# A change to a kernel

A Trainium2 kernel in raw Bass. Each change is traced through the code before it is run; then its result is given, and at the end why.

## The inputs

From the reference program:

~~~python
D_MODEL = 1024
BATCH = 1
SEQ = 1024
DEPTH = 1
N_MEM = 256
MEM_HEADS = 4
MEM_HEAD_DIM = D_MODEL // MEM_HEADS
HEAD_DIM = 64
SWA_HEADS = D_MODEL // HEAD_DIM
SWA_KV_HEADS = 4
WINDOW = 128
BLOCK = 128
REL_BUCKETS = 32
REL_MAX_DIST = 128
CONV_WIDTH = D_MODEL
CONV_K = 3
D_FF = 2816
EPS = 1e-6
NEG_INF = -1e30
POS_PAD = 1 << 30
Q_WIDTH = SWA_HEADS * HEAD_DIM
KV_WIDTH = SWA_KV_HEADS * HEAD_DIM
IN_WIDTHS = (Q_WIDTH, KV_WIDTH, KV_WIDTH, CONV_WIDTH, CONV_WIDTH, CONV_WIDTH, D_MODEL, D_MODEL)
IN_WIDTH = Q_WIDTH + 2 * KV_WIDTH + 3 * CONV_WIDTH + 2 * D_MODEL
kernel_name = "hybrid_gated_swa_shortconv_macaron"
_drawn_inputs = setup_inputs
def setup_inputs(seed: int = 0) -> dict:
    key = jax.random.key(seed)
    ks = jax.random.split(key, 24)
    f32 = jnp.float32
    def dense(k, shape, fan_in):
        return jax.random.normal(k, shape, f32) * (fan_in ** -0.5)
    def gain(k, shape):
        return 1.0 + 0.05 * jax.random.normal(k, shape, f32)
    L = DEPTH
    x = jax.random.normal(ks[0], (BATCH, SEQ, D_MODEL), f32)
    mem = jax.random.normal(ks[1], (BATCH, N_MEM, D_MODEL), f32)
    offsets = jax.random.randint(ks[2], (BATCH, 1), 0, 1024, dtype=jnp.int32)
    positions = offsets + jnp.arange(SEQ, dtype=jnp.int32)[None, :]
    return {
        "x": x,
        "mem": mem,
        "positions": positions,
        "rel_bias": 0.5 * jax.random.normal(ks[3], (REL_BUCKETS, SWA_HEADS), f32),
        "ffn1_norm": gain(ks[4], (L, D_MODEL)),
        "ffn1_w_gu": dense(ks[5], (L, D_MODEL, 2 * D_FF), D_MODEL),
        "ffn1_w_down": dense(ks[6], (L, D_FF, D_MODEL), D_FF),
        "mix_norm": gain(ks[7], (L, D_MODEL)),
        "w_in": dense(ks[8], (L, D_MODEL, IN_WIDTH), D_MODEL),
        "sinks": 0.5 * jax.random.normal(ks[9], (L, SWA_HEADS), f32),
        "conv_w": dense(ks[10], (L, CONV_K, CONV_WIDTH), CONV_K),
        "w_out": dense(ks[11], (L, D_MODEL, D_MODEL), D_MODEL),
        "xattn_norm": gain(ks[12], (L, D_MODEL)),
        "mem_norm": gain(ks[13], (L, D_MODEL)),
        "xattn_wq": dense(ks[14], (L, D_MODEL, D_MODEL), D_MODEL),
        "xattn_wkv": dense(ks[15], (L, D_MODEL, 2 * D_MODEL), D_MODEL),
        "xattn_wo": dense(ks[16], (L, D_MODEL, D_MODEL), D_MODEL),
        "ffn2_norm": gain(ks[17], (L, D_MODEL)),
        "ffn2_w_gu": dense(ks[18], (L, D_MODEL, 2 * D_FF), D_MODEL),
        "ffn2_w_down": dense(ks[19], (L, D_FF, D_MODEL), D_FF),
        "final_norm": gain(ks[20], (D_MODEL,)),
    }
def setup_inputs(seed=0):
    import zlib
    import numpy as np
    out = dict(_drawn_inputs(seed))
    spreads = {}
    factors = {'sinks': 8.0, 'xattn_norm': 8.0, 'mem_norm': 8.0, 'ffn2_norm': 3.254}
    for name, (base, spread) in spreads.items():
        noise = np.random.default_rng([zlib.crc32(name.encode()), seed]).standard_normal(out[name].shape)
        drawn = base * np.exp(spread * noise) if base else spread * noise
        out[name] = __import__('jax').numpy.asarray(drawn.astype(out[name].dtype))
    for name, factor in factors.items():
        out[name] = (out[name] * factor).astype(out[name].dtype)
    return out
~~~

## The kernel

This version passes the check below. Parts that the changes do not touch are left out, as marked.

~~~python
from contextlib import ExitStack
import numpy as np
import concourse.bass as bass
from concourse import mybir
F32, F32R, I32 = mybir.dt.float32, mybir.dt.float32r, mybir.dt.int32
ALU, ACT, AX = mybir.AluOpType, mybir.ActivationFunctionType, mybir.AxisListType
P = 128
D, S, F, M = 1024, 1024, 2816, 256
HALF = 512
DT, FT, NB = D // P, F // P, S // P
HEADS, KVH, HD = 16, 4, 64
MEM_HEADS, MHD = 4, 256
BUCKETS, MAX_DIST, WINDOW = 32, 128, 128
EPS, NEG_INF = 1e-6, -1e30
RUN = 384
ROWLEN = HEADS * RUN
REGION = P * ROWLEN + P * 3
POS_PAD = 1 << 30
POS_HIGH = 1 << 16
POS_ROW = P + S
KV_BLOCKS, FFN_BLOCKS, QKV_BLOCKS, CONV_BLOCKS, Q_BLOCKS, O_BLOCKS = 16, 3 * FT, 12, 48, 8, 8
KV0 = 0
# ... lines 23 to 28 left out
BLOCKS = FFN2 + FFN_BLOCKS
# ... lines 30 to 33 left out
CREDIT = 32
LAG = 4
POS_STEPS = 18
def need(eng, sem, n):
    if isinstance(n, int) and n <= 0:
        return
    eng.wait_ge(sem, n + CREDIT)
def stand(eng, passed):
    eng.sem_inc(passed, 1)
def hs(h):
    return slice(h * HALF, (h + 1) * HALF)
def build(nc, xT, memT, weights, gains, conv_w, table, onehot, sinks, positions, out):
    with ExitStack() as ctx:
        def sb(name, shape, dt=F32):
            return ctx.enter_context(nc.sbuf_tensor(name, shape, dt))
        def psum(name, shape):
            return ctx.enter_context(nc.psum_tensor(name, shape, F32))
        def sem(name):
            return ctx.enter_context(nc.semaphore(name))
        def overlay(*groups):
            found, biggest = [], max(groups, key=lambda g: sum(int(np.prod(s[1:])) for _, s, _ in g))
            for g in groups:
                if g is not biggest:
                    with ExitStack() as inner:
                        found += [inner.enter_context(nc.sbuf_tensor(*t)) for t in g]
            found += [ctx.enter_context(nc.sbuf_tensor(*t)) for t in biggest]
            byname = {t.name: t for t in found}
            return [byname[n] for g in groups for n, _, _ in g]
        h = sb("h", [P, 2, DT, S], F32R)
        x, kz, vv, qs, pt = overlay(
            [("x", [P, DT, S], F32)],
            [("kz", [P, 2, 2, 2, 2, P], F32R),
             ("vv", [P, 2, 2, 256], F32R),
             ("qs", [P, 2, DT, P], F32R),
             ("pt", [P, 2, 2, 2, 256], F32R)])
        qkv = sb("qkv", [P, QKV_BLOCKS, S])
        wsp = sb("wsp", [P, 2, 2, 1024], F32R)
        raw = sb("raw", [P, 2, 1024])
        rstd = sb("rstd", [P, S])
        sq = sb("sq", [P, 2, HALF])
        memh, act, gate, up, bias, sc, vst, mrg, cu, cv, kx, vx, qx, sx, px = overlay(
            [("memh", [P, 2, DT, M], F32R)],
            [("act", [P, 2, S], F32R), ("gate", [P, S], F32), ("up", [P, S], F32)],
            [("bias", [P, 4, HALF], F32),
             ("sc", [P, 4, 2, 258], F32),
             ("vst", [P, 2, P], F32)],
            [("mrg", [P, 2, S], F32R), ("cu", [P, S + 2], F32), ("cv", [P, S], F32)],
            [("kx", [P, 2, 2, M], F32R), ("vx", [P, 2, 2, MHD], F32R), ("qx", [P, 2, 2, 2, 256], F32R),
             ("sx", [P, 2, HALF], F32), ("px", [P, 2, 2, 2, 256], F32R)])
        gn = sb("gn", [P, 6, DT])
        cw = sb("cw", [P, DT, 3])
        ident = sb("ident", [P, P])
        ones = sb("ones", [P, P])
        snk = sb("snk", [P, HEADS])
        tab = sb("tab", [BUCKETS + 1, HEADS])
        epst = sb("epst", [P, 1])
        nmx = sb("nmx", [P, 4, 2])
        rs = sb("rs", [P, 4, 2])
        rden = sb("rden", [P, 4, 2])
        hot = qkv[0:BUCKETS + 1, 6, 0:RUN]
        vrow = qkv[0:HEADS, 7, 0:RUN]
        negt = qkv[:, 8, 0:P]
        ipos = qkv[0:1, 5, :].bitcast(I32)
        work = (qkv[0:1, 4, :], qkv[0:1, 11, :])
        fpos = (qkv[0:1, 6, :], qkv[0:1, 7, :])
        fpad = (qkv[0:1, 8, P:2 * P], qkv[0:1, 8, 2 * P:3 * P])
        odd = sb("odd", [1, 4])
        steps = sb("steps", [1, NB])
        flags = sb("flags", [1, 1 + NB], I32)
        mem = qkv[:, 4:6, :].rearrange("p a (b m) -> p (a b) m", m=M)
        kvT = qkv[:, 0:4, :].rearrange("p a (b m) -> p (a b) m", m=M)
        vnat = qkv[:, 9:11, :]
        kmem = qkv[:, 8:10, :].rearrange("p a (b m) -> p (a b) m", m=M)
        vmem = qkv[:, 10:12, :]
        cC, cB, cG, cA = (qkv[:, 8 + n, :] for n in range(4))
        acc = x[:, 0:4, :].rearrange("p a (b k) -> p (a b) k", k=2 * P)
        prod = x[:, 4:8, :].rearrange("p a (b k) -> p (a b) k", k=2 * P)
        krow = bias[:, 0, :].rearrange("p (c k) -> p c k", c=2)
        rel, hit = bias[:, 1, 0:2 * P], bias[:, 1, 2 * P:4 * P]
        bkt, one_of = bias[:, 2, 0:2 * P], bias[:, 2, 2 * P:4 * P]
        qcol = bias[:, 3, 0:2]
        trow = sc[:, 0:2, :, :].rearrange("p a h k -> p (a h k)")
        def square(bi, half, k):
            return sq[:, k % 2, :] if bi == 0 else qkv[:, k, hs(half)]
        psA = psum("psA", [P, 2, HALF])
        psB = psum("psB", [P, 2, HALF])
        psD = psum("psD", [P, 4, HALF])
        def psS(n):
            return psA[:, n % 4, :] if n % 4 < 2 else psB[:, n % 4 - 2, :]
        def psQ(n):
            return psA[:, n % 2, :] if n % 4 != 2 else psB[:, 0, :]
        psV = psB[:, 1, 0:P]
        def psT(n):
            return psD[:, n % 2, :]
        def psO(n):
            return psD[:, 2 + n % 2, :]
        bias_dram = nc.dram_tensor("bias_dram", (NB * REGION,), F32)
        vrow_dram = nc.dram_tensor("vrow_dram", (ROWLEN,), F32)
        kv_dram = nc.dram_tensor("kv_dram", (P, 4, 1024), F32)
        x_dram = nc.dram_tensor("x_dram", (P, DT, S), F32)
        pos_dram = nc.dram_tensor("pos_dram", (2 * POS_ROW,), F32)
        const_in = sem("const_in")
        mem_in = sem("mem_in")
        x_in = sem("x_in")
        out_done = sem("out_done")
        tab_in = sem("tab_in")
        vrow_out = sem("vrow_out")
        bias_made = sem("bias_made")
        pos_in = sem("pos_in")
        pos_halves = sem("pos_halves")
        pos_saved = sem("pos_saved")
        rows_in = sem("rows_in")
        region_out = sem("region_out")
        gen = sem("gen")
        tables_done = sem("tables_done")
        kv_saved, kv_back = sem("kv_saved"), sem("kv_back")
        x_saved, x_back = sem("x_saved"), sem("x_back")
        raw_in = [sem("raw_in0"), sem("raw_in1")]
        bias_in = [sem(f"bias_in{n}") for n in range(4)]
        setup = sem("setup")
        vec_setup = sem("vec_setup")
        vrow_mm, vrow_cp = sem("vrow_mm"), sem("vrow_cp")
        counted = {}
        def csem(name, engine):
            s = sem(name)
            counted.setdefault(engine, []).append(s)
            return s
        w_high = csem("w_high", "pool")
        w_ready = csem("w_ready", "pool")
        half_done = csem("half_done", "pe")
        d_full = csem("d_full", "pe")
        ss_full = csem("ss_full", "pe")
        a_read, b_read = csem("a_read", "dve"), csem("b_read", "dve")
        x_added = csem("x_added", "dve")
        h_high = csem("h_high", "act")
        h_low = csem("h_low", "dve")
        sq_made = csem("sq_made", "act")
        root = csem("root", "act")
        rstd_made = csem("rstd_made", "dve")
        silu_done = csem("silu_done", "act")
        act_mid = csem("act_mid", "dve")
        act_high = csem("act_high", "act")
        act_low = csem("act_low", "dve")
        qs_high, qs_low = csem("qs_high", "act"), csem("qs_low", "pool")
        xq_low = csem("xq_low", "dve")
        kz_high, kz_low = csem("kz_high", "act"), csem("kz_low", "dve")
        vst_made = csem("vst_made", "act")
        v_turned = csem("v_turned", "pe")
        vv_high, vv_low = csem("vv_high", "act"), csem("vv_low", "dve")
        qk_done = csem("qk_done", "pe")
        scored = csem("scored", "dve")
        maxed = csem("maxed", "dve")
        sunk = csem("sunk", "dve")
        exp_done = csem("exp_done", "act")
        inverted = csem("inverted", "dve")
        normed = csem("normed", "pool")
        turned = csem("turned", "pe")
        pt_high, pt_low = csem("pt_high", "act"), csem("pt_low", "dve")
        pv_done = csem("pv_done", "pe")
        o_out = csem("o_out", "act")
        conv_v = csem("conv_v", "dve")
        conv_s = csem("conv_s", "act")
        xo_high, xo_low = csem("xo_high", "act"), csem("xo_low", "dve")
        act_passed, pool_passed = sem("act_passed"), sem("pool_passed")
        m_high, m_low = sem("m_high"), sem("m_low")
        m_sq, m_ss, m_root, m_rstd = sem("m_sq"), sem("m_ss"), sem("m_root"), sem("m_rstd")
        m_turned, m_copied = sem("m_turned"), sem("m_copied")
        outs = sem("outs")
        kxs, kxl = csem("kxs", "act"), csem("kxl", "dve")
        def credits(eng, name):
            for s in counted[name]:
                eng.sem_inc(s, CREDIT)
        def region(r, q0, nq, extra, dims):
            return bass.AP(bias_dram, r * REGION + q0 * ROWLEN + extra, [[ROWLEN, nq], *dims])
        def windows(eng, slot):
            for t in range(-4, 12):
                slot(0, t)
            with eng.Fori(1, NB // 2) as i:
                for t in range(-4, 12):
                    slot(i, t)
            for t in range(12, 12 + 4 + LAG):
                slot(NB // 2 - 1, t)
        def unit(i, t):
            if isinstance(i, int) and not 0 <= 16 * i + t < NB * DT:
                return None
            return 16 * i + t, 2 * i + t // 8, t // 8 % 2, t % 8
        def prepared(i, t, at):
            if t % 4 != at or t >= 12 or (isinstance(i, int) and 16 * i + t < -4):
                return None
            g = t // 4 + 1
            return 4 * i + g, 2 * i + g // 2, g // 2 % 2, g % 2
        block = ctx.enter_context(nc.Block())
        @block.sync
        def _(sp):
            def fetch(n, s):
                sp.dma_start(raw[:, s, :], weights[n, :, :] if isinstance(n, int)
                             else weights[bass.ds(n, 1), :, :].rearrange("a p n -> p (a n)")).then_inc(raw_in[s], 16)
# ... lines 231 to 237 left out
            def bias_unit(r, par, j, u):
                need(sp, scored, u - 3)
                dst = bias[:, j % 4, :].rearrange("p (h s k) -> p h s k", h=2, s=2)
                for half in range(2):
                    slot = 1 - par if half == 0 else par
                    sp.dma_start(dst[:, :, slot, :], region(r, 0, P, 2 * j * RUN + P + half * P, [[RUN, 2], [1, P]])
                                 ).then_inc(bias_in[j % 4], 16)
# ... lines 245 to 258 left out
        def _(pool):
# ... lines 260 to 266 left out
            def split(n, s, i):
                pool.wait_ge(raw_in[s], 16 * (i + 1))
                need(pool, half_done, 2 * n - 2)
                stand(pool, pool_passed)
                pool.tensor_scalar(wsp[:, s, 0, :], raw[:, s, :], 1.0, 0.0, ALU.mult, ALU.add).then_inc(w_high, 1)
                need(pool, w_high, n + 1)
                pool.tensor_tensor(wsp[:, s, 1, :], raw[:, s, :], wsp[:, s, 0, :].bitcast(F32),
                                   ALU.subtract).then_inc(w_ready, 1)
            def normalise(parts, ring, u):
                need(pool, inverted, u + 1)
                stand(pool, pool_passed)
                for hh, part in enumerate(parts):
                    ins = pool.tensor_scalar(part, part, rden[:, ring, hh:hh + 1], 0.0, ALU.mult, ALU.add)
                ins.then_inc(normed, 1)
# ... lines 281 to 283 left out
            THRESHOLDS = STARTS[1:] + [WINDOW]
            HEAD_STEPS = 4 * (BUCKETS + 1)
            BLOCK_STEPS = 8 + 2 * len(THRESHOLDS) + HEAD_STEPS
# ... lines 287 to 289 left out
                def step(ins):
                    nonlocal n
                    n += 1
                    ins.then_inc(gen, 1)
                    pool.wait_ge(gen, base + n)
                    stand(pool, pool_passed)
# ... lines 296 to 344 left out
            def swa_slot(i, t):
                if r := prepared(i, t, 1):
                    g, b, par, pr = r
                    blk = bass.ds(b * P, P)
                    need(pool, qs_high, g + 1)
                    stand(pool, pool_passed)
                    pool.tensor_tensor(qs[:, 1, 4 * pr:4 * pr + 4, :], qkv[:, 4 * pr:4 * pr + 4, blk],
                                       qs[:, 0, 4 * pr:4 * pr + 4, :].bitcast(F32), ALU.subtract).then_inc(qs_low, 1)
                if r := unit(i, t - 1):
                    u, b, par, j = r
                    normalise([sc[:, j % 4, hh, 0:2 * P] for hh in range(2)], j % 4, u)
# ... lines 356 to 368 left out
        def _(pe):
            credits(pe, "pe")
            def three(o, lhs, rhs, start, stop):
                pe.matmul(o, lhs[0], rhs[0], start=start, stop=False)
                pe.matmul(o, lhs[0], rhs[1], start=False, stop=False)
                return pe.matmul(o, lhs[1], rhs[0], start=False, stop=stop)
            def wtile(n, m):
                s = n % 2
                return [wsp[:, s, part, m * P:(m + 1) * P] for part in range(2)]
            def column(n, s, bank, read, use, first=None):
                need(pe, w_ready, n + 1)
                for half in range(2):
                    need(pe, read, 2 * use + half - 1)
                    for k in range(DT):
                        if first is not None:
                            first(half, k)
                        ins = three(bank[:, half, :], wtile(s, k), [h[:, part, k, hs(half)] for part in range(2)],
                                    k == 0, k == DT - 1)
                    ins.then_inc(half_done, 1)
            def rows(n, s, dn, rhs, ready=None):
                need(pe, w_ready, n + 1)
                for r in range(16):
                    half, m = r // 8, r % 8
                    if ready is not None and m == 0:
                        ready(half)
                    need(pe, x_added, 16 * dn + r - 3)
                    ins = three(psD[:, r % 4, :], wtile(s, m), rhs(half), True, True)
                    ins.then_inc(half_done if m == 7 else d_full, 1)
            def boundary(bi):
                def first(half, k):
                    r = 16 * bi + 8 * half + k
                    need(pe, h_low, r + 1)
                    if bi > 0:
                        squares(bi, half, k)
                return first
            def squares(bi, half, k):
                r = 16 * bi + 8 * half + k
                need(pe, sq_made, r + 1)
                pe.matmul((psD if bi == 0 else psB)[:, half, :], ones[:, :], square(bi, half, k), start=(k == 0), stop=(k == DT - 1)
                          ).then_inc(ss_full, 1)
# ... lines 409 to 417 left out
            def kv_block(n, s, bank, read, use):
                need(pe, w_ready, n + 1)
                need(pe, read, use)
                for k in range(DT):
                    ins = three(bank[:, 0, 0:M], wtile(s, k), [memh[:, part, k, :] for part in range(2)],
                                k == 0, k == DT - 1)
                ins.then_inc(half_done, 2)
            def turn_values(t):
                need(pe, (a_read, b_read)[t % 2], (DT + t) // 2 + 1)
                for mt in range(2):
                    n = 2 * t + mt
                    if n >= 2:
                        pe.wait_ge(m_copied, n - 1)
                    pe.transpose(psD[:, 2 + n % 2, 0:P], kvT[:, DT + t, mt * P:(mt + 1) * P], ident[:, :]
                                 ).then_inc(m_turned, 1)
# ... lines 433 to 443 left out
            def use_a(u):
                return u - 4
            def use_b(u):
                return u - 4
            def ffn(n0, a0, b0, d0, bi):
                def act_rhs(half):
                    return [act[:, part, hs(half)] for part in range(2)]
                def act_ready(t):
                    def wait(half):
                        need(pe, act_low, 2 * t + half + 1)
                    return wait
# ... lines 455 to 458 left out
                def body(t, n, s):
                    column(n, s, psA, a_read, use_a(a0) + t)
                    rows(n + 1, s + 1, d0 + t - 1, act_rhs, act_ready(t0 + t - 1))
                    column(n + 2, s, psB, b_read, use_b(b0) + t)
# ... lines 463 to 519 left out
            def mrg_rhs(half):
                return [mrg[:, part, hs(half)] for part in range(2)]
            def mrg_ready(t):
                def wait(half):
                    need(pe, act_low, 2 * (CONV_T + t) + half + 1)
                return wait
            A, B = use_a(CONV_A), use_b(CONV_B)
            def conv_tile(t, n, s, peeled):
                column(n, s, psA, a_read, A + 3 * t)
                column(n + 1, s + 1, psB, b_read, B + 2 * t)
                k = 2
                if not peeled:
                    rows(n + 2, s, CONV_D + t - 1, mrg_rhs, mrg_ready(t - 1))
                    k = 3
                column(n + k, s + k, psA, a_read, A + 3 * t + 1)
                column(n + k + 1, s + k + 1, psB, b_read, B + 2 * t + 1)
                column(n + k + 2, s + k + 2, psA, a_read, A + 3 * t + 2)
            conv_tile(0, CONV0, CONV0, True)
            with pe.Fori(1, DT) as t:
                conv_tile(t, CONV0 - 1 + 6 * t, CONV0 + 5, False)
            rows(Q0 - 1, Q0 - 1, CONV_D + DT - 1, mrg_rhs, mrg_ready(DT - 1))
            need(pe, b_read, 2 * use_b(Q_B))
            column(Q0, 0, psA, a_read, use_a(Q_A), first=boundary(2))
            need(pe, root, 6)
            column(Q0 + 1, 1, psB, b_read, use_b(Q_B))
            with pe.Fori(1, Q_BLOCKS // 2) as i:
                column(Q0 + 2 * i, 0, psA, a_read, use_a(Q_A) + i)
                column(Q0 + 2 * i + 1, 1, psB, b_read, use_b(Q_B) + i)
            need(pe, a_read, 2 * use_a(FFN2_A))
            need(pe, b_read, 2 * use_b(FFN2_B))
            def xattn_head(hd):
                need(pe, x_added, 16 * (O_D + 2 * hd))
                need(pe, kxl, 2 * hd + 2)
                def qk(v):
                    u = 64 + 4 * hd + v
                    need(pe, xq_low, 4 * hd + v + 1)
                    need(pe, scored, u - 3)
                    for qb in range(2):
                        for kt in range(2):
                            ins = three(psS(v)[:, qb * 256:(qb + 1) * 256],
                                        [qx[:, v % 2, part, kt, qb * P:(qb + 1) * P] for part in range(2)],
                                        [kx[:, part, kt, :] for part in range(2)], kt == 0, kt == 1)
                    ins.then_inc(qk_done, 1)
                def turn(v):
                    u = 64 + 4 * hd + v
                    need(pe, normed, u + 1)
                    need(pe, pt_low, u - 1)
                    for mt in range(2):
                        for qb in range(2):
                            ins = pe.transpose(psT(v)[:, mt * 256 + qb * P:mt * 256 + (qb + 1) * P],
                                               sx[:, v % 2, qb * 256 + mt * P:qb * 256 + (mt + 1) * P], ident[:, :])
                    ins.then_inc(turned, 1)
                def pv(v):
                    u = 64 + 4 * hd + v
                    need(pe, pt_low, u + 1)
                    need(pe, xo_low, 4 * hd + v - 1)
                    for dt in range(2):
                        for mt in range(2):
                            ins = three(psO(v)[:, dt * 256:(dt + 1) * 256],
                                        [vx[:, part, mt, dt * P:(dt + 1) * P] for part in range(2)],
                                        [px[:, v % 2, part, mt, :] for part in range(2)], mt == 0, mt == 1)
                    ins.then_inc(pv_done, 1)
                qk(0)
                for v in range(5):
                    if v + 1 < 4:
                        qk(v + 1)
                    if v < 4:
                        turn(v)
                    if v >= 1:
                        pv(v - 1)
                need(pe, xo_low, 4 * hd + 4)
                for kk in range(2):
                    rows(O0 + 2 * hd + kk, kk, O_D + 2 * hd + kk, lambda half: [
                        h[:, part, bass.ds(2 * hd + kk, 1), hs(half)].rearrange("p a s -> p (a s)")
                        for part in range(2)])
            with pe.Fori(0, MEM_HEADS) as hd:
                xattn_head(hd)
            ffn(FFN2, FFN2_A, FFN2_B, FFN2_D, 3)
            need(pe, b_read, 2 * (use_b(FFN2_B) + FT))
            for half in range(2):
                for k in range(DT):
                    squares(4, half, k)
        @block.scalar
        def _(act_e):
            e = act_e
            credits(e, "act")
            e.dma_start(gn[:, :, :], gains).then_inc(const_in, 16)
            e.dma_start(mem, memT).then_inc(mem_in, 16)
            e.dma_start(tab[0:BUCKETS, :], table).then_inc(tab_in, 16)
            e.dma_start(hot, onehot).then_inc(tab_in, 16)
            e.dma_start(cw[:, :, :], conv_w).then_inc(const_in, 16)
            e.dma_start(snk[:, :], bass.AP(sinks.tensor, 0, [[0, P], [1, HEADS]])).then_inc(const_in, 16)
            for k in range(DT):
                e.dma_start(x[:, k, :], xT[:, k, :]).then_inc(x_in, 16)
            e.wait_ge(const_in, 48)
            e.wait_ge(mem_in, 16)
            for k in range(DT):
                e.activation(memh[:, 0, k, :], mem[:, k, :], ACT.Copy, scale=gn[:, 4, k:k + 1]).then_inc(m_high, 1)
                if k >= 2:
                    e.wait_ge(m_ss, k - 1)
                e.activation(sq[:, k % 2, 0:M], mem[:, k, :], ACT.Square).then_inc(m_sq, 1)
            e.wait_ge(m_ss, DT)
            e.wait_ge(vec_setup, 2)
            e.activation(rstd[:, 0:M], psD[:, 1, 0:M], ACT.Sqrt, bias=epst[:, 0:1], scale=1.0 / D).then_inc(m_root, 1)
            def bias_by_distance():
                e.wait_ge(vrow_cp, 1)
                e.dma_start(bass.AP(vrow_dram, 0, [[RUN, HEADS], [1, RUN]]), vrow).then_inc(vrow_out, 16)
            def bias_shifted():
                e.wait_ge(vrow_out, 16)
                e.dma_start(bass.AP(bias_dram, REGION, [[ROWLEN + 1, P], [1, ROWLEN]]),
                            bass.AP(vrow_dram, 0, [[0, P], [1, ROWLEN]])).then_inc(bias_made, 16)
                e.wait_ge(setup, 4)
                for q in range(4):
                    e.dma_start(region(0, 0, P, P + q * 4 * RUN, [[RUN, 4], [1, P]]),
                                negt.rearrange("p (a k) -> p a k", a=1).to_broadcast([P, 4, P])
                                ).then_inc(bias_made, 16)
            def bias_block0():
                e.wait_ge(bias_made, 16 * 5)
                e.dma_start(region(0, 0, P, 2 * P, [[RUN, HEADS], [1, P]]),
                            region(1, 0, P, 2 * P, [[RUN, HEADS], [1, P]])).then_inc(bias_made, 16)
            def high(bi, half, k, gain):
                e.activation(h[:, 0, k, hs(half)], x[:, k, hs(half)], ACT.Copy,
                             scale=gn[:, gain, k:k + 1]).then_inc(h_high, 1)
            def squares(bi, half, k):
                if bi == 0:
                    need(e, ss_full, 8 * half + k - 1)
                e.activation(square(bi, half, k), x[:, k, hs(half)], ACT.Square).then_inc(sq_made, 1)
            def roots(bi):
                for half in range(2):
                    need(e, ss_full, 16 * bi + 8 * (half + 1))
                    e.activation(rstd[:, hs(half)], (psD if bi == 0 else psB)[:, half, :], ACT.Sqrt, bias=epst[:, 0:1],
                                 scale=1.0 / D).then_inc(root, 1)
            def boundary(bi, dn, gain):
                for half in range(2):
                    for k in range(DT):
                        if dn is not None:
                            need(e, x_added, 16 * dn + 8 * half + k + 1)
                        if gain is not None:
                            high(bi, half, k, gain)
                        squares(bi, half, k)
                roots(bi)
            bias_by_distance()
            e.wait_ge(x_in, 16 * DT)
            for half in range(2):
                for k in range(DT):
                    high(0, half, k, 0)
            e.wait_ge(m_ss, DT)
            for half in range(2):
                for k in range(DT):
                    squares(0, half, k)
            need(e, a_read, 8)
            need(e, b_read, 8)
            roots(0)
            e.wait_ge(m_copied, 16)
            e.dma_start(kv_dram[:, 0:2, :], qkv[:, 0:2, :]).then_inc(kv_saved, 16)
            e.dma_start(kv_dram[:, 2:4, :], vnat).then_inc(kv_saved, 16)
            e.dma_start(ipos, positions).then_inc(pos_in, 16)
            bias_shifted()
            def ffn(s0, a0, t0):
                with e.Fori(0, FT) as t:
                    for half in range(2):
                        need(e, a_read, 2 * (a0 - 4 + t) + half + 1)
                        e.activation(gate[:, hs(half)], gate[:, hs(half)], ACT.Silu).then_inc(silu_done, 1)
                    for half in range(2):
                        need(e, act_mid, 2 * (t0 + t) + half + 1)
                        e.activation(act[:, 0, hs(half)], up[:, hs(half)], ACT.Copy).then_inc(act_high, 1)
            ffn(0, FFN1_A, FFN1_T)
            bias_block0()
            e.wait_ge(pos_halves, POS_STEPS)
            for c in range(2):
                e.dma_start(bass.AP(pos_dram, c * POS_ROW, [[P, 1], [1, P]]), fpad[c]).then_inc(pos_saved, 16)
                e.dma_start(bass.AP(pos_dram, c * POS_ROW + P, [[S, 1], [1, S]]), fpos[c]).then_inc(pos_saved, 16)
            e.wait_ge(kv_saved, 32)
            e.wait_ge(pos_saved, 16 * 4)
            boundary(1, FFN1_D + FT - 1, 1)
            need(e, x_added, 16 * CONV_D)
            e.dma_start(x_dram[:, :, :], x[:, :, :]).then_inc(x_saved, 16)
            e.wait_ge(x_saved, 16)
            need(e, h_low, 32)
            e.wait_ge(tables_done, 1)
            need(e, a_read, 2 * 32)
            need(e, b_read, 2 * 32)
            def swa_slot(i, t):
                if r := prepared(i, t, 3):
                    g, b, par, pr = r
                    need(e, v_turned, g + 1)
                    need(e, pv_done, 4 * g - 4)
                    e.activation(vv[:, 0, par, pr * P:(pr + 1) * P], psV, ACT.Copy).then_inc(vv_high, 1)
                if r := unit(i, t):
                    u, b, par, j = r
                    need(e, maxed, u + 1)
                    for hh in range(2):
                        part = sc[:, j % 4, hh, 0:2 * P + 1]
                        ins = e.activation(part, part, ACT.Exp, bias=nmx[:, j % 4, hh:hh + 1],
                                           accum_out=rs[:, j % 4, hh:hh + 1])
                    ins.then_inc(exp_done, 1)
                if r := prepared(i, t, 0):
                    g, b, par, pr = r
                    blk = bass.ds(b * P, P)
                    need(e, qk_done, 4 * g - 4)
                    stand(e, act_passed)
                    e.activation(qs[:, 0, 4 * pr:4 * pr + 4, :], qkv[:, 4 * pr:4 * pr + 4, blk], ACT.Copy
                                 ).then_inc(qs_high, 1)
                    for kh in range(2):
                        own = slice(kh * HD, (kh + 1) * HD)
                        e.activation(kz[own, 0, pr, kh, par, :], qkv[own, 8 + pr, blk], ACT.Copy).then_inc(kz_high, 1)
                    need(e, v_turned, g - 1)
                    stand(e, act_passed)
                    e.activation(vst[:, pr, :], qkv[:, 10 + pr, blk], ACT.Copy).then_inc(vst_made, 1)
                if r := unit(i, t - 2):
                    u, b, par, j = r
                    need(e, turned, u + 1)
                    need(e, pv_done, u - 1)
                    e.activation(pt[:, j % 2, 0, :, :].rearrange("p s k -> p (s k)"), psT(j), ACT.Copy
                                 ).then_inc(pt_high, 1)
                if r := unit(i, t - 4):
                    u, b, par, j = r
                    need(e, pv_done, u + 1)
                    stand(e, act_passed)
                    for hh in range(2):
                        ins = e.activation(qkv[hh * HD:(hh + 1) * HD, j, bass.ds(b * P, P)],
                                           psO(j)[hh * HD:(hh + 1) * HD, hh * P:(hh + 1) * P], ACT.Copy)
                    ins.then_inc(o_out, 1)
            windows(e, swa_slot)
            need(e, pv_done, 64)
            e.dma_start(x[:, :, :], x_dram[:, :, :]).then_inc(x_back, 16)
            def conv_tile(t):
                need(e, conv_v, 12 * t + 2)
                stand(e, act_passed)
                tap = cw[:, bass.ds(t, 1), 0:1].rearrange("p a b -> p (a b)")
                for half in range(2):
                    e.activation(cv[:, hs(half)], cu[:, half * HALF:(half + 1) * HALF], ACT.Copy, scale=tap
                                 ).then_inc(conv_s, 1)
                for half in range(2):
                    need(e, b_read, 2 * (CONV_B - 4 + 2 * t + 1) + half + 1)
                    e.activation(cG[:, hs(half)], cG[:, hs(half)], ACT.Sigmoid).then_inc(conv_s, 1)
                for half in range(2):
                    need(e, a_read, 2 * (CONV_A - 4 + 3 * t + 2) + half + 1)
                    e.activation(cA[:, hs(half)], cA[:, hs(half)], ACT.Sigmoid).then_inc(conv_s, 1)
                for half in range(2):
                    need(e, act_mid, 2 * (CONV_T + t) + half + 1)
# ... lines 761 to 769 left out
            def xattn_head(hd):
# ... lines 771 to 776 left out
                def queries(v):
                    need(e, qk_done, 64 + 4 * hd + v - 1)
                    stand(e, act_passed)
                    e.activation(qx[:, v % 2, 0, :, :], qkv[:, bass.ds(2 * hd, 2), v * 256:(v + 1) * 256], ACT.Copy,
                                 scale=MHD ** -0.5).then_inc(qs_high, 1)
                def exps(v):
                    u = 64 + 4 * hd + v
                    need(e, maxed, u + 1)
                    need(e, turned, u - 1)
                    for qb in range(2):
                        part = sx[:, v % 2, qb * 256:(qb + 1) * 256]
                        ins = e.activation(part, psS(v)[:, qb * 256:(qb + 1) * 256], ACT.Exp,
                                           bias=nmx[:, v, qb:qb + 1], accum_out=rs[:, v, qb:qb + 1])
                    ins.then_inc(exp_done, 1)
                def high(v):
                    u = 64 + 4 * hd + v
                    need(e, turned, u + 1)
                    need(e, pv_done, u - 1)
                    e.activation(px[:, v % 2, 0, :, :].rearrange("p s k -> p (s k)"), psT(v), ACT.Copy
                                 ).then_inc(pt_high, 1)
                def outp(v):
                    need(e, pv_done, 64 + 4 * hd + v + 1)
                    stand(e, act_passed)
                    e.activation(h[:, 0, bass.ds(2 * hd, 2), v * 256:(v + 1) * 256],
                                 psO(v).rearrange("p (d q) -> p d q", d=2), ACT.Copy).then_inc(xo_high, 1)
                queries(0)
                queries(1)
                for v in range(6):
                    if v < 4:
                        exps(v)
                    if v + 2 < 4:
                        queries(v + 2)
                    if 0 <= v - 1 < 4:
                        high(v - 1)
                    if 0 <= v - 2 < 4:
                        outp(v - 2)
            with e.Fori(0, MEM_HEADS) as hd:
                xattn_head(hd)
            boundary(3, O_D + DT - 1, 3)
            ffn(FT, FFN2_A, FFN2_T)
            boundary(4, FFN2_D + FT - 1, None)
            for half in range(2):
                for k in range(0, DT, 4):
                    e.wait_ge(outs, 8 * half + k + 4)
                    e.dma_start(out[:, k:k + 4, hs(half)], qkv[:, k:k + 4, hs(half)]).then_inc(out_done, 16)
            e.wait_ge(out_done, 16 * 4)
        @block.vector
        def _(v_e):
            e = v_e
            credits(e, "dve")
            e.memset(tab[BUCKETS:BUCKETS + 1, :], NEG_INF).then_inc(vec_setup, 1)
            e.memset(epst[:, :], EPS).then_inc(vec_setup, 1)
            e.wait_ge(vrow_mm, 1)
            e.tensor_copy(vrow, psD[0:HEADS, 0, 0:RUN]).then_inc(vrow_cp, 1)
            e.wait_ge(const_in, 48)
            for k in range(DT):
                e.wait_ge(m_high, k + 1)
                e.scalar_tensor_tensor(out=memh[:, 1, k, :], in0=mem[:, k, :], scalar=gn[:, 4, k:k + 1],
                                       in1=memh[:, 0, k, :].bitcast(F32), op0=ALU.mult, op1=ALU.subtract
                                       ).then_inc(m_low, 1)
            e.wait_ge(m_root, 1)
            e.reciprocal(rstd[:, 0:M], rstd[:, 0:M]).then_inc(m_rstd, 1)
            e.wait_ge(m_rstd, 1)
            def low(bi, half, k, gain):
                r = 16 * bi + 8 * half + k
                need(e, h_high, r + 1)
                e.scalar_tensor_tensor(out=h[:, 1, k, hs(half)], in0=x[:, k, hs(half)], scalar=gn[:, gain, k:k + 1],
                                       in1=h[:, 0, k, hs(half)].bitcast(F32), op0=ALU.mult, op1=ALU.subtract
                                       ).then_inc(h_low, 1)
            def rstds(bi):
                for half in range(2):
                    need(e, root, 2 * bi + half + 1)
                    e.reciprocal(rstd[:, hs(half)], rstd[:, hs(half)]).then_inc(rstd_made, 1)
                need(e, rstd_made, 2 * bi + 2)
            def add(n, dn, r, scale):
                half, m = r // 8, r % 8
                if m == 7:
                    need(e, half_done, 2 * n + half + 1)
                else:
                    need(e, d_full, 14 * dn + 7 * half + m + 1)
                need(e, x_added, 16 * dn + r - 15)
                e.scalar_tensor_tensor(out=x[:, m, hs(half)], in0=psD[:, r % 4, :], scalar=scale,
                                       in1=x[:, m, hs(half)], op0=ALU.mult, op1=ALU.add).then_inc(x_added, 1)
            def boundary(bi, n, dn, scale, gain):
                for r in range(17):
                    if r < 16:
                        add(n, dn, r, scale)
                    if r >= 1 and gain is not None:
                        low(bi, (r - 1) // 8, (r - 1) % 8, gain)
                rstds(bi)
            def copy_values(t):
                for mt in range(2):
                    n = 2 * t + mt
                    e.wait_ge(m_turned, n + 1)
                    e.tensor_copy(vnat[:, mt, t * P:(t + 1) * P], psD[:, 2 + n % 2, 0:P]).then_inc(m_copied, 1)
            for n in range(KV_BLOCKS):
                bank, read = ((psA, a_read), (psB, b_read))[n % 2]
                need(e, half_done, 2 * n + 2)
                e.tensor_tensor(kvT[:, n, :], bank[:, 0, 0:M], rstd[:, 0:M], ALU.mult).then_inc(read, 1)
                if n == 0:
                    e.wait_ge(x_in, 16 * DT)
                low(0, n // DT, n % DT, 0)
                if n >= DT + 2:
                    copy_values(n - DT - 2)
            copy_values(DT - 2)
            copy_values(DT - 1)
            rstds(0)
            def look_at_positions():
                steps_done = 0
                e.wait_ge(pos_in, 16)
                e.wait_ge(vrow_out, 16)
                def step(ins):
                    nonlocal steps_done
                    steps_done += 1
                    ins.then_inc(pos_halves, 1)
                    e.wait_ge(pos_halves, steps_done)
                for b in range(NB):
                    ins = e.memset(steps[:, b:b + 1], float(b - 1))
                step(ins)
                step(e.memset(fpad[0], float(POS_PAD // POS_HIGH)))
                step(e.memset(fpad[1], 0.0))
                step(e.tensor_scalar(work[0].bitcast(I32), ipos, 16, None, ALU.arith_shift_right))
                step(e.tensor_scalar(work[1].bitcast(I32), ipos, POS_HIGH - 1, None, ALU.bitwise_and))
                for c in range(2):
                    step(e.tensor_copy(fpos[c], work[c].bitcast(I32)))
                for c in range(2):
                    step(e.tensor_tensor(work[c][:, 1:], fpos[c][:, 1:], fpos[c][:, 0:S - 1], ALU.subtract))
                step(e.scalar_tensor_tensor(out=work[0][:, 1:], in0=work[0][:, 1:], scalar=float(POS_HIGH),
                                            in1=work[1][:, 1:], op0=ALU.mult, op1=ALU.add))
                step(e.tensor_scalar(work[0][:, 1:], work[0][:, 1:], 1.0, None, ALU.not_equal))
                step(e.tensor_reduce(odd[:, 0:1], work[0][:, 1:], AX.X, ALU.max))
                step(e.tensor_scalar(odd[:, 1:2], fpos[0][:, 0:1], float(POS_PAD // POS_HIGH - 1), None, ALU.is_ge))
                step(e.tensor_scalar(odd[:, 2:3], fpos[0][:, 0:1], float(POS_PAD // POS_HIGH), None, ALU.is_le))
                step(e.tensor_tensor(odd[:, 1:2], odd[:, 1:2], odd[:, 2:3], ALU.mult))
                step(e.tensor_tensor(odd[:, 0:1], odd[:, 0:1], odd[:, 1:2], ALU.max))
                step(e.tensor_copy(flags[:, 0:1], odd[:, 0:1]))
                step(e.tensor_scalar(flags[:, 1:], steps[:, :], odd[:, 0:1], 1.0, ALU.mult, ALU.add))
            def ffn(n0, s0, t0, dn0):
                b1 = 2 * ((FFN1_B if n0 == FFN1 else FFN2_B) - 4)
                def gates(t):
                    n = n0 + 3 * t - 1 if not isinstance(t, int) else n0
                    for half in range(2):
                        need(e, half_done, 2 * n + half + 1)
                        e.tensor_tensor(gate[:, hs(half)], psA[:, half, :], rstd[:, hs(half)], ALU.mult
                                        ).then_inc(a_read, 1)
                def ups(t):
                    for half in range(2):
                        need(e, half_done, 2 * (n0 + 3 * t + 1) + half + 1)
                        e.tensor_tensor(up[:, hs(half)], psB[:, half, :], rstd[:, hs(half)], ALU.mult
                                        ).then_inc(b_read, 1)
                        need(e, b_read, b1 + 2 * t + half + 1)
                        need(e, silu_done, 2 * (s0 + t) + half + 1)
                        e.tensor_tensor(up[:, hs(half)], up[:, hs(half)], gate[:, hs(half)], ALU.mult
                                        ).then_inc(act_mid, 1)
                    for half in range(2):
                        need(e, act_high, 2 * (t0 + t) + half + 1)
                        need(e, act_mid, 2 * (t0 + t) + half + 1)
                        e.tensor_tensor(act[:, 1, hs(half)], up[:, hs(half)], act[:, 0, hs(half)].bitcast(F32),
                                        ALU.subtract).then_inc(act_low, 1)
                gates(0)
                ups(0)
                if n0 == FFN1:
                    look_at_positions()
                with e.Fori(1, FT) as t:
                    gates(t)
                    for r in range(16):
                        add(n0 + 3 * t, dn0 + t - 1, r, 0.5)
                    ups(t)
            ffn(FFN1, 0, FFN1_T, FFN1_D)
            boundary(1, QKV0 - 1, FFN1_D + FT - 1, 0.5, 1)
            def project(i, n0, scale=None):
                for par, (bank, read) in enumerate(((psA, a_read), (psB, b_read))):
                    for half in range(2):
                        need(e, half_done, 2 * (n0 + 2 * i + par) + half + 1)
                        dst = qkv[:, bass.ds(2 * i + par, 1), hs(half)].rearrange("p a s -> p (a s)")
                        if scale is None:
                            e.tensor_tensor(dst, bank[:, half, :], rstd[:, hs(half)], ALU.mult).then_inc(read, 1)
                        else:
                            e.scalar_tensor_tensor(out=dst, in0=bank[:, half, :], scalar=scale,
                                                   in1=rstd[:, hs(half)], op0=ALU.mult, op1=ALU.mult).then_inc(read, 1)
            e.wait_ge(kv_saved, 32)
            e.wait_ge(pos_saved, 16 * 4)
            e.wait_ge(bias_made, 16 * 6)
            with e.Fori(0, DT // 2) as i:
                project(i, QKV0, HD ** -0.5)
            with e.Fori(DT // 2, QKV_BLOCKS // 2) as i:
                project(i, QKV0)
            need(e, a_read, 2 * 32)
            need(e, b_read, 2 * 32)
            e.wait_ge(x_saved, 16)
            e.wait_ge(tables_done, 1)
# ... lines 968 to 1015 left out
            def conv_tile(t, peeled):
                v = 12 * t
                A, B = a0 + 3 * t, b0 + 2 * t
                n = CONV0 if peeled else CONV0 - 1 + 6 * t
                k = 2 if peeled else 3
                def scaled(dst, bank, read, n):
                    for half in range(2):
                        need(e, half_done, 2 * n + half + 1)
                        e.tensor_tensor(dst[:, hs(half)], bank[:, half, :], rstd[:, hs(half)], ALU.mult
                                        ).then_inc(read, 1)
# ... lines 1026 to 1085 left out
                def queries(v):
                    need(e, qs_high, 2 * NB + 4 * hd + v + 1)
                    e.scalar_tensor_tensor(out=qx[:, v % 2, 1, :, :],
                                           in0=qkv[:, bass.ds(2 * hd, 2), v * 256:(v + 1) * 256],
                                           scalar=MHD ** -0.5, in1=qx[:, v % 2, 0, :, :].bitcast(F32),
                                           op0=ALU.mult, op1=ALU.subtract).then_inc(xq_low, 1)
                def maxes(v):
                    u = 64 + 4 * hd + v
                    need(e, qk_done, u + 1)
                    e.tensor_reduce(nmx[:, v, :], psS(v).rearrange("p (h k) -> p h k", h=2), AX.X, ALU.max,
                                    negate=True).then_inc(maxed, 1)
                def invert(v):
                    u = 64 + 4 * hd + v
                    need(e, exp_done, u + 1)
                    e.reciprocal(rden[:, v, :], rs[:, v, :]).then_inc(inverted, 1)
                    e.sem_inc(scored, 1)
                def low_part(v):
                    need(e, pt_high, 64 + 4 * hd + v + 1)
                    e.tensor_tensor(px[:, v % 2, 1, :, :].rearrange("p s k -> p (s k)"), psT(v),
                                    px[:, v % 2, 0, :, :].rearrange("p s k -> p (s k)").bitcast(F32), ALU.subtract
                                    ).then_inc(pt_low, 1)
                def outp(v):
                    need(e, xo_high, 4 * hd + v + 1)
                    dst = h[:, :, bass.ds(2 * hd, 2), v * 256:(v + 1) * 256]
                    e.tensor_tensor(dst[:, 1, :, :], psO(v).rearrange("p (d q) -> p d q", d=2),
                                    dst[:, 0, :, :].bitcast(F32), ALU.subtract).then_inc(xo_low, 1)
# ... lines 1112 to 1138 left out
def launch_arrays(x, mem, positions, rel_bias, ffn1_norm, ffn1_w_gu, ffn1_w_down, mix_norm, w_in, sinks, conv_w,
# ... lines 1140 to 1144 left out
    def tiles(a):
        return a.reshape(-1, P, a.shape[1]).transpose(1, 0, 2)
    def columns(w):
        return w.reshape(DT, P, -1, P).transpose(2, 1, 0, 3).reshape(-1, P, D)
    def rows(w):
        return w.reshape(-1, P, D)
    def ffn(gu, down):
        gate, up, dn = columns(gu[:, :F]), columns(gu[:, F:]), rows(down)
        seq = [gate[0:1], up[0:1]]
        for t in range(1, FT):
            seq += [gate[t:t + 1], dn[t - 1:t], up[t:t + 1]]
        return seq + [dn[FT - 1:FT]]
# ... lines 1157 to 1175 left out
    return {
        "xT": tiles(x[0].T), "memT": tiles(mem[0].T), "weights": np.concatenate(blocks, 0), "gains": gains,
        "conv_w": conv_w[0][:, chan].reshape(3, DT, P).transpose(2, 1, 0), "table": rel_bias[:, order],
        "onehot": onehot, "sinks": sinks[:, order], "positions": positions,
    }
def bucket(n):
    return int(np.searchsorted(STARTS, n, side="right")) - 1
STARTS = list(range(16)) + [int(np.ceil(16 * (MAX_DIST / 16) ** (n / 16) - 1e-9)) for n in range(16)]
def kernel(**inputs):
# ... lines 1185 to 1188 left out
    for name, a in launch_arrays(**{k: np.asarray(v) for k, v in inputs.items()}).items():
        a = np.ascontiguousarray(a)
        arrays[f"in_{name}"] = a
        args[name] = nc.dram_tensor(f"in_{name}", a.shape, mybir.dt.from_np(a.dtype), kind="ExternalInput").ap()
    out = nc.dram_tensor("out_T", (P, DT, S), F32, kind="ExternalOutput").ap()
    build(nc, *[args[n] for n in ("xT", "memT", "weights", "gains", "conv_w", "table", "onehot", "sinks",
                                  "positions")], out)
    got = run_bass_kernel_spmd(nc, [arrays], core_ids=[0]).results[0]["out_T"]
    return np.asarray(got).transpose(1, 0, 2).reshape(D, S).T[None]
~~~

## The check

Each version is built for the chip and then run in the instruction-level simulator with its race detector on. The run must end, and the outputs must be finite and agree with the reference within bounds. A version can fail by a data race, a semaphore race, a deadlock, NaN or inf, wrong values, a read of memory that it has not written, or a refusal by the build. The simulator fills memory that was never written with NaN and refuses most reads of bytes that still belong to an earlier tile.

## Change 1, to the kernel above

~~~diff
--- before.py
+++ after.py
@@ -659,14 +659,13 @@
                         squares(bi, half, k)
                 roots(bi)
             bias_by_distance()
-            e.wait_ge(x_in, 16 * DT)
-            for half in range(2):
-                for k in range(DT):
-                    high(0, half, k, 0)
             e.wait_ge(m_ss, DT)
             for half in range(2):
                 for k in range(DT):
+                    if half == 0:
+                        e.wait_ge(x_in, 16 * (k + 1))
                     squares(0, half, k)
+                    high(0, half, k, 0)
             need(e, a_read, 8)
             need(e, b_read, 8)
             roots(0)
~~~

### Trace

1. The diff has one hunk, in the scalar-engine stream after `bias_by_distance()`.
   - Removed: `e.wait_ge(x_in, 16 * DT)`, a wait for 128, and the loop that issued sixteen `high(0, half, k, 0)`.
   - Added, for half 0 only: `e.wait_ge(x_in, 16 * (k + 1))` before `squares(0, half, k)`.
   - Moved: `high(0, half, k, 0)` now follows each square.
   - Touched: `x` (SBUF), `h[:, 0]`, `sq`, and the semaphores `x_in`, `h_high`, `sq_made` and `ss_full`. No shape or bank changes.

2. Who raises `x_in`? The same stream issues `e.dma_start(x[:, k, :], xT[:, k, :]).then_inc(x_in, 16)` for k = 0..7, with no wait between the eight. Each writes `x[:, k, :]`, 128 partitions by 1024 fp32. The total is 8 * 16 = 128. `x_in` is a plain `sem`, outside the `counted` lists, so no CREDIT offset applies and the new waits read 16, 32, ..., 128.

3. Trip half 0, k = 0 waits for 16, then `squares(0, 0, 0)` reads `x[:, 0, 0:512]`. Can a different transfer meet this count? Up to eight DMAs are in flight on one semaphore. The Trainium skill, on why a DMA increments by 16, says that engines finish independently and that two DMAs in flight sharing one semaphore can fill each other's counts. Here 16 may be made of engine completions from k = 0 and k = 1 together.

4. Does the issuing queue close that? All eight are issued from ACT in order of k, and each has 128 partitions outermost. The skill's DMA page states that completion is not FIFO per issuing engine and that nothing orders DMAs across the 16 engines. Issue order therefore does not turn 16 into "transfer 0 has landed".

5. Does an earlier wait on this stream close it? The lines before the loop wait on `const_in` 48, `mem_in` 16, `m_ss`, `vec_setup` and `vrow_cp`. None is `x_in`, and none is raised by an x load. `e.wait_ge(mem_in, 16)` covers an earlier DMA to other bytes. No printed wait covers x before the loop.

6. Middle trip k = 3 waits for 64, which any mix of the eight transfers' increments can reach, so `x[:, 3, :]` is not tied to it. Last trip k = 7 waits for 128, the full total; that one is sound, and half 1 runs behind it. The seven waits 16..112 are the ambiguous ones.

7. Do the other DMA waits use partial counts this way? `const_in` waits for 48, all three of its loads. `raw_in` has one semaphore per slot. `bias_made` waits for 16 * 5 and then 16 * 6, and `bias_block0` issues the sixth only after the first five are complete. Each is unambiguous; the removed 128 was of the same kind.

8. Does moving `high` after `squares` break the vector side? `low(0, ...)` runs after `e.wait_ge(x_in, 16 * DT)` at n = 0 and needs `h_high` r + 1. `high` still issues r = 0..15 in order, so counts and values agree. The vector reads of x stay covered by the full 128.

9. Can the new order make a cycle? `squares(0, half, k)` needs `ss_full` 8 * half + k - 1, so `h_high` now advances only as PE consumes squares: `h_high` 3 needs `ss_full` 1. Vector at n = 2 needs `h_high` 3 before its n = 4 result, and PE's `kv_block` needs `read` counts from vector. If PE issued all squares after all kv blocks, this would lock. The PE lines that place `squares(0, ...)` among the kv blocks are left out, so this remains open.

10. Is `sq` still safe? `e.wait_ge(m_ss, DT)` still precedes the loop, so the memory squares have been consumed before `sq[:, k % 2, :]` is overwritten. Within the loop, `need(e, ss_full, 8 * half + k - 1)` gives k = 2 a wait for 1, which frees slot 0. Across halves, half 1 k = 0 waits for 7, which frees slot 0 after k = 6. Closed. `high` writes only `h[:, 0]`, which PE reads behind `h_low`.

11. Weighing. The first fault met is the wait for 16 on `x_in` while eight unordered DMAs raise it; it exists on every schedule of the printed code. The unordered read of x that follows it is the same fault's consequence, and the possible lock rests on unseen PE order and comes later. The forecast is a semaphore race, reported at one of the partial `x_in` waits.

Verdict before the run: it fails with a semaphore race (chance of passing: 4 in 100).

### Result

The version failed with a semaphore race.

~~~text
SemaphoreRace: Activation (I-6024) waits for semaphore $102 x_in >= 16, which can be met by Activation (I-5985) (incremented it to 16) and also by Activation (I-5992) (incremented it to 128): on hardware the wait may pass after either.
~~~

## Trying a fix

Steps 3, 4 and 6 of the trace found this fault. In the message, the wait is k = 0's `x_in >= 16`; I-5985 raised `x_in` to 16 and I-5992, another increment, to 128. Each x load needs its own semaphore, and the vector stream's full wait must cover all eight.

~~~diff
--- before.py
+++ after.py
@@ -135,5 +135,5 @@
         const_in = sem("const_in")
         mem_in = sem("mem_in")
-        x_in = sem("x_in")
+        x_in = [sem(f"x_in{k}") for k in range(DT)]
         out_done = sem("out_done")
         tab_in = sem("tab_in")
@@ -611,5 +611,5 @@
             e.dma_start(snk[:, :], bass.AP(sinks.tensor, 0, [[0, P], [1, HEADS]])).then_inc(const_in, 16)
             for k in range(DT):
-                e.dma_start(x[:, k, :], xT[:, k, :]).then_inc(x_in, 16)
+                e.dma_start(x[:, k, :], xT[:, k, :]).then_inc(x_in[k], 16)
             e.wait_ge(const_in, 48)
             e.wait_ge(mem_in, 16)
@@ -664,5 +664,5 @@
                 for k in range(DT):
                     if half == 0:
-                        e.wait_ge(x_in, 16 * (k + 1))
+                        e.wait_ge(x_in[k], 16)
                     squares(0, half, k)
                     high(0, half, k, 0)
@@ -874,5 +874,6 @@
                 e.tensor_tensor(kvT[:, n, :], bank[:, 0, 0:M], rstd[:, 0:M], ALU.mult).then_inc(read, 1)
                 if n == 0:
-                    e.wait_ge(x_in, 16 * DT)
+                    for k in range(DT):
+                        e.wait_ge(x_in[k], 16)
                 low(0, n // DT, n % DT, 0)
                 if n >= DT + 2:
~~~

Each wait for 16 now counts the only transfer on its semaphore, and both readers of `x` wait for their own bytes. Seven semaphores are added. A left-out use of `x_in` would break the build. The larger risk is the possible lock of step 9: `h_high` now advances behind `ss_full`, and if the left-out PE lines issue the x squares after the kv blocks, the run deadlocks. That leaves the forecast near even. Chance of passing: 56 in 100.

The patched version passed the check.

The run confirms that the eight-way split removes the semaphore race, and that nothing else in the fused order fails the check; the patched version was not run on a chip. It cures the fault: each wait now counts one load. The change keeps its waits per load and its fused loop, at the cost of seven more semaphores. The forecast's possible lock, which rested on left-out PE lines, did not occur.

## Why change 1 failed

The rule is on the Trainium skill's DMA page: completion is not FIFO per issuing engine, and two in-flight DMAs on one semaphore can fill each other's count. Before the change, `e.wait_ge(x_in, 16 * DT)` protected these loads, since 128 needs all eight. A chip could be harmed too: that page records stale reads on trn2 from a shared semaphore, and here `squares` and `high` could read `x` before it lands (not run).

The trace in hindsight. The forecast was right. Steps 3 and 4 decided it, and steps 2 and 6 recount correctly.

Step 9's lock doubt rested on left-out PE lines; the patched version keeps `squares` before `high` and ran to the end, so no lock follows from that order.

Step 7's "Each is unambiguous" leans, for `raw_in`, on fetch pacing in left-out lines. Step 10's closing on `h_low` leans partly on unprinted FFN lines.

To carry over. When one full-total wait on several in-flight DMAs is split into partial waits, check for each wait that every increment it does not count is ordered after the wait, or after all the increments that it counts. While several DMAs are in flight unordered on one semaphore, a partial count does not name a transfer, even with one issuing engine.
